# A change to a kernel

A Trainium2 kernel in raw Bass. Each change is traced through the code before it is run; then its result is given, and at the end why.

## The inputs

From the reference program:

~~~python
D_MODEL = 1024
BATCH = 1
SEQ = 256
DEPTH = 4
N_MIXERS = 3
HEAD_DIM = 64
PLE_DIM = 256
D_FF = 4 * D_MODEL
NORM_EPS = 1e-6
NEG_INF = -1e30
Q_BLOCK = 128
REL_BUCKETS = 32
REL_MAX_DIST = 128
REL_HEADS = D_MODEL // HEAD_DIM
DA_HEADS = D_MODEL // (2 * HEAD_DIM)
DA_IN = 3 * D_MODEL
NSA_HEADS = D_MODEL // HEAD_DIM
NSA_KV_GROUPS = 4
NSA_GROUP_SIZE = NSA_HEADS // NSA_KV_GROUPS
NSA_CMP_LEN = 32
NSA_CMP_STRIDE = 16
NSA_CMP_HIDDEN = 256
NSA_SEL_LEN = 64
NSA_TOP_N = 16
NSA_WINDOW = 512
NSA_Q_CHUNK = 64
NSA_FORCE_SCORE = 1e4
NSA_KV_DIM = NSA_KV_GROUPS * HEAD_DIM
NSA_IN = NSA_HEADS * HEAD_DIM + 6 * NSA_KV_DIM + 3 * NSA_HEADS
FOX_HEADS = D_MODEL // HEAD_DIM
FOX_IN = 3 * D_MODEL + FOX_HEADS
N_DA = (DEPTH + 2) // 3
N_NSA = (DEPTH + 1) // 3
N_FOX = DEPTH // 3
DEPTH_2 = 2
D_FF_2 = 2816
SSD_EXPAND = 2
SSD_D_INNER = SSD_EXPAND * D_MODEL
SSD_HEAD_DIM = 64
SSD_HEADS = SSD_D_INNER // SSD_HEAD_DIM
SSD_GROUPS = 4
SSD_HPG = SSD_HEADS // SSD_GROUPS
def setup_inputs(seed=0):
    out = dict(first_inputs(seed))
    for name, value in second_inputs(seed + 1).items():
        if name != "x":
            out[name + "_2"] = value
    return out
def setup_inputs(seed=0):
    import zlib
    import numpy as np
    out = dict(_drawn_inputs(seed))
    spreads = {}
    factors = {'da_subln': 2.905,
     'ln_ffn1_2': 8.0,
     'ln_mix_2': 7.162,
     'conv_b_2': 30.361,
     'd_skip_2': 28.112,
     'ssd_norm_2': 39.371,
     'q_lora_norm_2': 8.0,
     'kv_lora_norm_2': 8.0,
     'q_norm_2': 8.0,
     'k_norm_2': 8.0,
     'ln_ffn2_2': 8.0}
    for name, (base, spread) in spreads.items():
        noise = np.random.default_rng([zlib.crc32(name.encode()), seed]).standard_normal(out[name].shape)
        drawn = base * np.exp(spread * noise) if base else spread * noise
        out[name] = __import__('jax').numpy.asarray(drawn.astype(out[name].dtype))
    for name, factor in factors.items():
        out[name] = (out[name] * factor).astype(out[name].dtype)
    return out
~~~

## The kernel

This version passes the check below. Parts that the changes do not touch are left out, as marked.

~~~python
import math
from contextlib import ExitStack, contextmanager
import numpy as np
import concourse.bass as bass
from concourse import mybir
from concourse.alu_op_type import AluOpType as ALU
F32 = mybir.dt.float32
F32R = mybir.dt.float32r
I32 = mybir.dt.int32
ACT = mybir.ActivationFunctionType
AX = mybir.AxisListType
P = 128
D = 1024
S = 256
# ... lines 15 to 111 left out
def build(nc, d, out, stop=None):
    ctx = ExitStack()
    with ctx:
        sb = lambda n, s, dt=F32: ctx.enter_context(nc.sbuf_tensor(n, s, dt))
# ... lines 116 to 125 left out
        ident = sb("ident", [P, P])
# ... lines 127 to 133 left out
        ps = ctx.enter_context(nc.psum_tensor("ps", [P, 8, 512], F32))
# ... lines 135 to 150 left out
        s_d = sem("s_d")
# ... lines 152 to 228 left out
        s_qc = sem("s_qc")
# ... lines 230 to 262 left out
        bank = lambda b: ps[:, b, :].rearrange("p (g t) -> p g t", g=2)
# ... lines 264 to 282 left out
        def sp_wide(E, w, cols, kc=DC):
# ... lines 284 to 300 left out
        def sp_glu(E, w13, w2, between=None):
# ... lines 302 to 342 left out
        def pe_T(E, xa, xb, b0, s, cols=S, kc=DC, k0=0, first=True, final=True, width=S, between=None):
# ... lines 344 to 372 left out
        def pe_wide(E, b0, s, between=None):
# ... lines 374 to 388 left out
        def pe_pair(E, b0, s, after=None, xa=ah, xb=al, first=True, final=True, s2=None):
            n0, a0, l0 = pe_block(E, S, DC)
            n1, a1, l1 = pe_block(E, S, DC)
            for k in range(DC):
# ... lines 393 to 400 left out
                if after is not None:
                    after(k)
        def pe_rows(E, xa, xb, out, s, cols=512, kcs=(4, 4)):
# ... lines 404 to 420 left out
        def pe_sums(E, pair, pairs, b, at=0):
# ... lines 422 to 428 left out
        def pe_spread(E, b, s):
            E.eng.wait_ge(s_rt, E.next(s_rt))
            for q in range(NT):
                last = nc.tensor.matmul(ps[:, b, q * P:(q + 1) * P], r2[:, q:q + 1].to_broadcast([P, P]), ident[:, :], start=True, stop=True)
# ... lines 433 to 455 left out
        def act_square(E, pair, src, s=s_sq):
# ... lines 457 to 472 left out
        def act_normed(E, nch, b, oh, mid=0, hi=0):
            act_std(E, nch, b)
            for _ in range(mid):
# ... lines 476 to 479 left out
            for _ in range(hi):
                act_hi(E)
        def dve_normed(E, src, gcol, nch, b, oh, ol, mid=0, lo=0):
            dve_rstd(E)
            for _ in range(mid):
# ... lines 485 to 489 left out
            for c in range(nch):
                nc.vector.scalar_tensor_tensor(out=tn[:, c, :], in0=src[:, c, :], scalar=gcol(c), in1=ps[:, b, 0:S],
                                               op0=ALU.mult, op1=ALU.mult).then_inc(s_un, E.adds(s_un))
                if c:
                    low(c - 1)
            low(nch - 1)
            for _ in range(lo):
                dve_lo(E)
        def act_scaled(E, gcol, squares=True, his=(), chunks=range(DC), freed=False):
            for c in chunks:
                if freed:
                    E.eng.wait_ge(s_fr, E.next(s_fr))
                if c in his:
                    for _ in range(his[c]):
                        act_hi(E)
                E.eng.wait_ge(s_x, E.next(s_x))
                if gcol is None:
                    nc.scalar.activation(ah[:, c, :], xT[:, c, :], ACT.Copy).then_inc(s_oh, E.adds(s_oh))
                else:
                    nc.scalar.activation(ah[:, c, :], xT[:, c, :], ACT.Copy, scale=gcol(c)).then_inc(s_oh, E.adds(s_oh))
                if squares and c % 2:
                    act_square(E, c // 2, xT[:, c - 1:c + 1, :], s_qd if c < 6 else s_sq)
        def dve_scaled(E, gcol, c):
            E.eng.wait_ge(s_oh, E.next(s_oh))
            if gcol is None:
                nc.vector.tensor_tensor(al[:, c, :], xT[:, c, :], ah[:, c, :].bitcast(F32), ALU.subtract).then_inc(s_ol, E.adds(s_ol))
            else:
                nc.vector.scalar_tensor_tensor(out=al[:, c, :], in0=xT[:, c, :], scalar=gcol(c), in1=ah[:, c, :].bitcast(F32),
                                               op0=ALU.mult, op1=ALU.subtract).then_inc(s_ol, E.adds(s_ol))
        ssq = view(sm, 616, [P, NT, 2])
        def act_rows_post(E, gcol, squares, ahead):
            for _ in range(ahead):
                act_hi(E)
            def square(q, h):
                E.eng.wait_ge(s_mm, E.next(s_mm))
                nc.scalar.activation(sq[:, 4 * q + 2 * h:4 * q + 2 * h + 2, :], bank(4 + 2 * q + h), ACT.Square, accum_out=ssq[:, q, h:h + 1]).then_inc(s_yq, E.adds(s_yq))
            def root(q):
                E.eng.wait_ge(s_yh, E.next(s_yh))
                nc.scalar.activation(std[:, q:q + 1], std[:, q:q + 1], ACT.Sqrt, scale=1.0 / D, bias=epsc).then_inc(s_yd, E.adds(s_yd))
            def scaled(q):
                E.eng.wait_ge(s_yk, E.next(s_yk))
                nc.scalar.activation(orow[:, q, 0:512], ps[:, 4 + 2 * q, :], ACT.Copy, scale=r2[:, q:q + 1]).then_inc(s_ywa, E.adds(s_ywa))
            square(0, 0)
            square(0, 1)
            root(0)
            square(1, 0)
            scaled(0)
            square(1, 1)
            root(1)
            scaled(1)
            act_scaled(E, gcol, squares)
            act_hi(E)
        def dve_rows_post(E, post, gcol, ahead):
            for _ in range(ahead):
                dve_lo(E)
            for q in range(NT):
                E.eng.wait_ge(s_yq, E.next(s_yq, 2))
                nc.vector.tensor_tensor(std[:, q:q + 1], ssq[:, q, 0:1], ssq[:, q, 1:2], ALU.add).then_inc(s_yh, E.adds(s_yh))
                E.eng.wait_ge(s_yd, E.next(s_yd))
                nc.vector.reciprocal(r2[:, q:q + 1], std[:, q:q + 1]).then_inc(s_yk, E.adds(s_yk))
                E.eng.wait_ge(s_yk, E.sofar(s_yk))
                nc.vector.tensor_scalar(orow[:, q, 512:D], ps[:, 5 + 2 * q, :], r2[:, q:q + 1], None, ALU.mult).then_inc(s_ywd, E.adds(s_ywd))
            for c in range(DC):
                if c % 2 == 0:
                    E.eng.wait_ge(s_yt, E.next(s_yt))
                nc.vector.scalar_tensor_tensor(out=xT[:, c, :], in0=ps[:, 6 + c % 4 // 2, (c % 2) * S:(c % 2) * S + S], scalar=post(c), in1=xT[:, c, :],
                                               op0=ALU.mult, op1=ALU.add).then_inc(s_x, E.adds(s_x))
                if c:
                    dve_scaled(E, gcol, c - 1)
            dve_scaled(E, gcol, DC - 1)
            dve_lo(E)
        def pe_row_chunks(E, b):
            for c in (2 * b, 2 * b + 1):
                for q in range(NT):
                    o = ps[:, 6 + b % 2, (c % 2) * S + q * P:(c % 2) * S + (q + 1) * P]
                    last = nc.tensor.transpose(o, orow[:, q, c * P:(c + 1) * P], ident[:, :])
            last.then_inc(s_yt, E.adds(s_yt))
# ... lines 567 to 578 stand in the diff
        def pe_outs(E):
            for u in range(4):
                E.eng.wait_ge(s_ol, E.next(s_ol, 2))
                blk, a, b = pe_block(E, D, 2)
                for q in range(NT):
                    t = slice(q * P, (q + 1) * P)
                    for h in range(2):
                        for k in range(2):
                            w = slice(512 * h, 512 * h + 512)
                            last = mm3(ps[:, 4 + 2 * q + h, :], ah[:, 2 * u + k, t], al[:, 2 * u + k, t], a[:, k, w], b[:, k, w],
                                       u == 0 and k == 0, u == 3 and k == 1)
                        if u == 3 and (q, h) != (1, 1):
                            last.then_inc(s_mm, E.adds(s_mm))
                ends(E, blk, last, s_mm if u == 3 else s_wd)
        yps = ps[:, 4:8, :].rearrange("p b (g t) -> p (b g) t", g=2)
        N_MLP = F_MLP // S
        N_GLU = F_GLU // S
        def pe_down(E, u, n, s, after=None):
            E.eng.wait_ge(s_hl, E.next(s_hl))
            blk, a, b = pe_block(E, D, 2)
            for m in range(DC):
                for k in range(2):
                    c = slice(m * P, (m + 1) * P)
                    last = mm3(yps[:, m, :], a[:, k, c], b[:, k, c], hh[:, u % 4, k], hl[:, u % 4, k],
                               u == 0 and k == 0 and m % 2 == 0, u == n - 1 and k == 1 and m % 2 == 1)
                if m == DC - 1:
                    ends(E, blk, last, s if u == n - 1 else s_wd)
                elif u == n - 1 and m % 2:
                    last.then_inc(s, E.adds(s))
                if u == n - 1 and after is not None:
                    after(m)
        def pe_down_rows(E, u, n, s):
            E.eng.wait_ge(s_hl, E.next(s_hl))
            blk, a, b = pe_block(E, D, 2)
            for q in range(NT):
                t = slice(q * P, (q + 1) * P)
                for h in range(2):
                    for k in range(2):
                        w = slice(512 * h, 512 * h + 512)
                        last = mm3(ps[:, 4 + 2 * q + h, :], hh[:, u % 4, k, t], hl[:, u % 4, k, t], a[:, k, w], b[:, k, w],
                                   u == 0 and k == 0, u == n - 1 and k == 1)
                    if u == n - 1 and (q, h) != (1, 1):
                        last.then_inc(s, E.adds(s))
            ends(E, blk, last, s if u == n - 1 else s_wd)
        def pe_mlp(E):
            back, hs0 = E.n.get(s_hr, 0), E.n.get(s_hs, 0)
            def h(u, between=None):
                if u == 3:
                    E.eng.wait_ge(s_hr, back + 2)
                if u >= 4:
                    E.eng.wait_ge(s_hs, hs0 + u - 3)
                pe_wide(E, 2 - 2 * (u % 2), s_md, between)
            def spread():
                pe_spread(E, 7, s_rs)
            pe_rows_turned(E, 18)
            pe_pair(E, 0, s_md, lambda k: pe_rows_later(E, k))
            pe_added_sums(E, 7, 3)
            h(2, spread)
            E.eng.wait_ge(s_st, E.next(s_st))
            for u in range(N_MLP):
                if u == N_MLP - 1:
                    E.eng.wait_ge(s_hs, hs0 + N_MLP - 2)
                    pe_p_rows(E)
                pe_down_rows(E, u, N_MLP, s_mm)
                if u + 3 < N_MLP:
                    h(u + 3)
            E.skip(s_hr, N_MLP)
            E.skip(s_hs, N_MLP - 2)
        def act_mlp(E):
            act_hi(E)
            act_std(E, DC, 7)
            act_hi(E)
            E.skip(s_rs)
            for u in range(N_MLP):
                E.eng.wait_ge(s_hr, E.next(s_hr))
                nc.scalar.activation(hh[:, u % 4], rr[:, u % 2], ACT.Square).then_inc(s_hh, E.adds(s_hh))
                if u >= 2:
                    act_hi(E)
                if u >= 2 and u < N_MLP - 1:
                    act_hi(E)
                if u == N_MLP - 1:
                    act_p_rows(E)
                    act_hi(E)
                    act_hi(E)
        def dve_mlp(E):
            dve_rstd(E)
            dve_lo(E)
            dve_spread(E, 7)
            def relu(u):
                nc.vector.scalar_tensor_tensor(out=rr[:, u % 2], in0=bank(u) if u < 2 else rr[:, u % 2], scalar=0.0, in1=st[:, :].unsqueeze(1).to_broadcast([P, 2, S]),
                                               op0=ALU.max, op1=ALU.mult).then_inc(s_hr, E.adds(s_hr))
            for u in range(2):
                E.eng.wait_ge(s_md, E.next(s_md))
                relu(u)
            for u in range(N_MLP):
                if u >= 2:
                    dve_halves(E, 2 - 2 * (u % 2), rr[:, u % 2])
                    relu(u)
                    dve_lo(E)
                E.eng.wait_ge(s_hh, E.next(s_hh))
                nc.vector.tensor_tensor(rr[:, u % 2], rr[:, u % 2], rr[:, u % 2], ALU.mult).then_inc(s_d, E.adds(s_d))
                E.eng.wait_ge(s_d, E.sofar(s_d))
                nc.vector.tensor_tensor(hl[:, u % 4], rr[:, u % 2], hh[:, u % 4].bitcast(F32), ALU.subtract).then_inc(s_hl, E.adds(s_hl))
                if u == 0 or 2 <= u < N_MLP - 1:
                    dve_lo(E)
                if u == N_MLP - 1:
                    dve_p_rows(E)
                    dve_lo(E)
                    dve_lo(E)
        def pe_p_rows(E):
            E.eng.wait_ge(s_p, E.next(s_p, 16))
            for c in range(2):
                for q in range(NT):
                    last = nc.tensor.transpose(bank(0)[:, c, q * P:(q + 1) * P], prow[:, q, c * P:(c + 1) * P], ident[:, :])
            last.then_inc(s_pt0, E.adds(s_pt0))
        def act_p_rows(E):
            E.eng.wait_ge(s_pt0, E.next(s_pt0))
            nc.scalar.activation(pT[:, :, :], bank(0), ACT.Copy).then_inc(s_pth, E.adds(s_pth))
        def dve_p_rows(E):
            E.eng.wait_ge(s_pth, E.next(s_pth))
            nc.vector.tensor_tensor(pTl[:, :, :], bank(0), pT[:, :, :].bitcast(F32), ALU.subtract).then_inc(s_ptl, E.adds(s_ptl))
        def pe_ple(E):
            E.eng.wait_ge(s_ptl, E.next(s_ptl))
            n, a, b = pe_block(E, D, 2)
            for m in range(DC):
                c = slice(m * P, (m + 1) * P)
                for k in range(2):
                    last = mm3(bank(m // 2)[:, m % 2, :], a[:, k, c], b[:, k, c], pT[:, k], pTl[:, k], k == 0, k == 1)
                if m == DC - 1:
                    ends(E, n, last, s_md)
                elif m % 2:
                    last.then_inc(s_md, E.adds(s_md))
            pe_rows_turned(E)
            pe_pair(E, 4, s_mm, lambda k: pe_rows_later(E, k))
            E.skip(s_sg, 4)
            pe_T(E, ah, al, 6, s_mm)
            pe_freeing(E, 7, s_mm)
        def act_ple(E, gcol):
            act_hi(E)
            def gate(j):
                E.eng.wait_ge(s_mm, E.next(s_mm))
                nc.scalar.activation(sg[:, 2 * j:2 * j + 2, :], bank(4 + j), ACT.Tanh, scale=0.5).then_inc(s_sg, E.adds(s_sg))
            gate(0)
            gate(1)
            act_hi(E)
            act_hi(E)
            gate(2)
            act_hi(E)
            act_scaled(E, gcol, chunks=range(0, 4), freed=True)
            gate(3)
            act_scaled(E, gcol, chunks=range(4, DC - 1), freed=True)
            act_scaled(E, gcol, chunks=range(DC - 1, DC))
            act_hi(E)
        def dve_ple(E, gcol):
            dve_lo(E)
            def add(j):
                w = sg[:, 2 * j:2 * j + 2, :]
                E.eng.wait_ge(s_md, E.next(s_md))
                E.eng.wait_ge(s_sg, E.next(s_sg))
                nc.vector.scalar_tensor_tensor(out=w, in0=w, scalar=1.0, in1=bank(j), op0=ALU.add, op1=ALU.mult).then_inc(s_d, E.adds(s_d))
                E.eng.wait_ge(s_d, E.sofar(s_d))
                x = xT[:, 2 * j:2 * j + 2, :]
                nc.vector.scalar_tensor_tensor(out=x, in0=w, scalar=0.5, in1=x, op0=ALU.mult, op1=ALU.add).then_inc(s_x, E.adds(s_x, 2))
            add(0)
            add(1)
            dve_lo(E)
            add(2)
            dve_lo(E)
            for c in range(4):
                dve_scaled(E, gcol, c)
            add(3)
            for c in range(4, DC):
                dve_scaled(E, gcol, c)
            dve_lo(E)
            dve_lo(E)
        tg = view(ar, 12288, [P, 2, 2, S])
        gr = view(ar, 13312, [P, 2, 2, S])
        fin = view(ar, 4096, [P, NT, D])
        ROWS = ((0, 0, 4), (0, 1, 5), (1, 0, 6), (1, 1, 4))
        def pe_x_rows(E, i):
            q, h, b = ROWS[i]
            if i == 3:
                E.eng.wait_ge(s_xt, 1)
            for c in range(4):
                last = nc.tensor.transpose(ps[:, b, c * P:(c + 1) * P], xT[:, 4 * h + c, q * P:(q + 1) * P], ident[:, :])
            last.then_inc(s_xr, E.adds(s_xr))
        def act_x_rows(E, i):
            q, h, b = ROWS[i]
            E.eng.wait_ge(s_xr, E.next(s_xr))
            nc.scalar.activation(fin[:, q, 512 * h:512 * h + 512], ps[:, b, :], ACT.Copy).then_inc(s_xt, E.adds(s_xt))
        def dve_fin(E):
            E.eng.wait_ge(s_xt, 4)
            for q, h, _ in ROWS:
                f = fin[:, q, 512 * h:512 * h + 512]
                E.eng.wait_ge(s_dn, E.next(s_dn))
                nc.vector.scalar_tensor_tensor(out=f, in0=ps[:, 4 + 2 * q + h, :], scalar=0.5, in1=f, op0=ALU.mult, op1=ALU.add).then_inc(s_fin, E.adds(s_fin))
        def sp_fin(E):
            rows = out[0].rearrange("(q p) n -> q p n", p=P)
            for i, (q, h, _) in enumerate(ROWS):
                E.eng.wait_ge(s_fin, i + 1)
                E.eng.dma_start(rows[q, :, 512 * h:512 * h + 512], fin[:, q, 512 * h:512 * h + 512]).then_inc(s_out, 16)
            E.eng.wait_ge(s_out, 16 * 4)
        def pe_glu(E, s_up, final=False):
            base, tgs, hs0 = E.n.get(s_hr, 0), E.n.get(s_tg, 0), E.n.get(s_hs, 0)
            def h(u, between=None):
                if u >= 2:
                    E.eng.wait_ge(s_hs, hs0 + 2 * u - 3)
                pe_wide(E, 2, s_md, between)
                if u >= 2:
                    E.eng.wait_ge(s_hs, hs0 + 2 * u - 2)
                else:
                    E.eng.wait_ge(s_tg, tgs + 1)
                    E.eng.wait_ge(s_hr, base + 1)
# ... lines 792 to 815 left out
            for b in range(4):
                if b == 2:
                    E.eng.wait_ge(s_ywd, E.next(s_ywd, 2))
                for c in (2 * b, 2 * b + 1):
                    for q in range(NT):
                        o = ps[:, b, (c % 2) * S + q * P:(c % 2) * S + (q + 1) * P]
                        last = nc.tensor.transpose(o, orow[:, q, c * P:(c + 1) * P], ident[:, :])
                last.then_inc(s_yt, E.adds(s_yt))
        def act_glu(E, final=False):
# ... lines 825 to 883 left out
        def dve_added(E, scale, gcol=None, los=(0, 0, 0, 1), s=s_x, ready=s_md, b0=4):
            for b in range(4):
# ... lines 886 to 894 left out
                for _ in range(los[b]):
# ... lines 896 to 904 left out
        def pe_attention(E, n, score, value, wide, last=None):
# ... lines 906 to 913 left out
            def turn(j):
# ... lines 915 to 917 left out
                for c in range(2):
                    for t in range(3):
                        mm = nc.tensor.transpose(ps[:, 4 + c, t * P:(t + 1) * P], scb[:, j % 2, c, t * P:(t + 1) * P], ident[:, :])
# ... lines 921 to 947 left out
        def pe_strip(E, kind, b, m, blk, s=s_mm):
# ... lines 949 to 958 left out
        def act_strip(E, kind, i, b, rooted="k"):
# ... lines 960 to 988 left out
        def pe_attention_strips(E, score, value, wide, evicted, scd, rooted="k", last=None):
            n, e, pc, od = 8, *(E.n.get(s, 0) for s in (s_e, s_pc, s_od))
            order = FIRST + LATER
            def turn(j):
# ... lines 993 to 995 left out
                for c in range(2):
                    for t in range(3):
                        mm = nc.tensor.transpose(ps[:, 4 + c, t * P:(t + 1) * P], scb[:, j % 2, c, t * P:(t + 1) * P], ident[:, :])
# ... lines 999 to 1040 left out
        def act_attention(E, n, squares=False, strips=False, rooted="k"):
# ... lines 1042 to 1076 left out
        def dve_attention(E, n, kind, table, wide=64, strips=False):
# ... lines 1078 to 1126 left out
            for j in range(n):
# ... lines 1128 to 1138 left out
                if strips:
                    for _ in AHEAD[j - 1] if j else FIRST[3:]:
# ... lines 1141 to 1153 left out
        def pe_turn_bank(E, b, src):
            for c in (2 * b, 2 * b + 1):
                for q in range(NT):
                    o = ps[:, b, (c % 2) * S + q * P:(c % 2) * S + (q + 1) * P]
                    last = nc.tensor.transpose(o, src[:, q, c * P:(c + 1) * P], ident[:, :])
            last.then_inc(s_tp, E.adds(s_tp))
        def pe_turn(E, src, ready, step=0):
# ... lines 1161 to 1178 left out
        def act_turn(E, scale=1.0, oh=None):
# ... lines 1180 to 1186 left out
        def dve_turn(E, scale=1.0, oh=None, ol=None):
# ... lines 1188 to 1206 left out
        packs, at = [], 0
# ... lines 1208 to 1222 left out
        def act_first(E):
            e = E.eng
            e.dma_start(ident[:, :], d["c_ident"]).then_inc(s_in, 16)
# ... lines 1226 to 1261 left out
        def pe_start(E):
            E.eng.wait_ge(s_g, E.next(s_g))
            for _ in range(10):
                nc.tensor.matmul(ps[:, 1, 0:P], ones[:, :], ones[:, :], start=True, stop=True)
            E.eng.wait_ge(s_in, n_in)
            for b in range(4):
                for c in (2 * b, 2 * b + 1):
                    for q in range(NT):
                        o = ps[:, 4 + b, (c % 2) * S + q * P:(c % 2) * S + (q + 1) * P]
                        last = nc.tensor.transpose(o, xrow[:, q, c * P:(c + 1) * P], ident[:, :])
                last.then_inc(s_tp, E.adds(s_tp))
            nc.tensor.transpose(ps[:, 2, 0:P], grow[:, :], ident[:, :]).then_inc(s_tp, E.adds(s_tp))
            E.eng.wait_ge(s_gn, n_gn)
            nc.tensor.transpose(ps[:, 3, 0:n2], g2row[0:n2, :], ident[0:n2, 0:n2]).then_inc(s_tp, E.adds(s_tp))
# ... lines 1276 to 1308 left out
        def dve_start(E, gcol):
# ... lines 1310 to 1319 left out
            for _ in range(3):
# ... lines 1321 to 1334 left out
        def sp_qkv(E, w, between=None, narrow=None):
# ... lines 1336 to 1343 left out
        def pe_first(E, b, s=s_mm):
# ... lines 1345 to 1355 left out
        def pe_da(E, layer):
# ... lines 1357 to 1382 left out
            pe_held(32, 7)
# ... lines 1384 to 1468 left out
        def dve_fox(E):
            nc.vector.tensor_tensor(fpk, ident[:, 0:16:2], ident[:, 32:48:2], ALU.add).then_inc(s_d, E.adds(s_d))
            for at in (65, 97):
                E.eng.wait_ge(s_d, E.sofar(s_d))
                nc.vector.tensor_tensor(fpk, fpk, ident[:, at:at + 16:2], ALU.add).then_inc(s_d, E.adds(s_d))
# ... lines 1474 to 1503 left out
            for _ in range(2):
# ... lines 1505 to 1538 left out
        def pe_nsa(E):
# ... lines 1540 to 1563 left out
            for n in range(2):
                for m in range(2):
                    last = nc.tensor.transpose(ps[:, n, 64 * m:64 * m + 60], gur[0:60, n, m * P:(m + 1) * P], ident[0:60, 0:60])
# ... lines 1567 to 1594 left out
            for q in range(NT):
# ... lines 1596 to 1600 left out
                for g in range(4):
                    last = nc.tensor.transpose(ps[:, 5, g * P:(g + 1) * P], pc[:, q * 16 + 4 * g:q * 16 + 4 * g + 4, :].rearrange("p h n -> p (h n)"), ident[:, :])
# ... lines 1603 to 1686 left out
        def dve_nsa(E):
# ... lines 1688 to 1694 left out
            for _ in range(2):
# ... lines 1696 to 1709 left out
            for _ in range(8):
# ... lines 1711 to 1856 left out
        def pe_turnq(E, u):
            for i, b in enumerate(TB[u % 2]):
                for c in range(2):
                    for q in range(NT):
                        k = (2 * i + c) * P
                        last = nc.tensor.transpose(ps[:, b, c * S + q * P:c * S + (q + 1) * P], xs[:, q, u, k:k + P], ident[:, :])
                last.then_inc(s_tp, E.adds(s_tp))
        def act_turnq(E, layer, u):
            norm = gg("ssd_norm_2", layer, 16)
            if u >= 2:
                E.eng.wait_ge(*read_q[layer, u - 2])
            for i, b in enumerate(TB[u % 2]):
                E.eng.wait_ge(s_tp, E.next(s_tp))
                for c in range(2):
                    last = nc.scalar.activation(bhq[u % 2][:, 2 * i + c, :], bank(b)[:, c, :], ACT.Copy, scale=norm(4 * u + 2 * i + c))
                last.then_inc(s_uh, E.adds(s_uh))
        def dve_turnq(E, layer, u):
            norm = gg("ssd_norm_2", layer, 16)
            for i, b in enumerate(TB[u % 2]):
                E.eng.wait_ge(s_uh, E.next(s_uh))
                for c in range(2):
                    last = nc.vector.scalar_tensor_tensor(out=blq[u % 2][:, 2 * i + c, :], in0=bank(b)[:, c, :], scalar=norm(4 * u + 2 * i + c),
                                                          in1=bhq[u % 2][:, 2 * i + c, :].bitcast(F32), op0=ALU.mult, op1=ALU.subtract)
                last.then_inc(s_ol, E.adds(s_ol, 2))
        def pe_ssd(E, layer):
            four, eight, dt = 4 * layer, 8 * layer, 9 * layer
            E.eng.wait_ge(s_small, E.next(s_small, n_small))
            nc.tensor.transpose(ps[:, 6, 0:120], crow[0:120, :], ident[0:120, 0:120]).then_inc(s_tp, E.adds(s_tp))
            cin0, xs0 = E.n.get(s_cin, 0), E.n.get(s_xs, 0)
            def x_rows(s):
                E.eng.wait_ge(s_mix, E.next(s_mix))
                if s >= 2:
                    E.eng.wait_ge(s_xs, xs0 + s - 1)
                for q in range(NT):
                    for c in range(2):
                        last = nc.tensor.transpose(ps[:, 5 + s % 2, q * S + c * P:q * S + (c + 1) * P], cout[:, s % 4, c, q * P:(q + 1) * P], ident[:, :])
                last.then_inc(s_tp, E.adds(s_tp))
            def decay_rows():
                E.eng.wait_ge(s_dt, dt + 5)
                for g in range(4):
                    nc.tensor.transpose(ps[:, 7, g * P:(g + 1) * P], bct[:, 0, g, 0:P], ident[:, :])
                for n, src in enumerate((dn[0:32, 0:P], dn[0:32, P:S], wsT[0:32, 0:P], eaT[0:32, 0:P])):
                    nc.tensor.transpose(ps[:, 6, S + 32 * n:S + 32 * n + 32], src, ident[0:32, 0:32])
                nc.tensor.matmul(ps[:, 6, 0:S], pick[0:32, :], acT[0:32, :], start=True, stop=True).then_inc(s_dt, 1)
            def z_half(i):
                n, a, b = pe_block(E, 512, 4)
                for q in range(NT):
                    for k in range(4):
                        t = slice(q * P, (q + 1) * P)
                        last = mm3(ps[:, q, :], ah[:, 4 * i + k, t], al[:, 4 * i + k, t], a[:, k, :], b[:, k, :], i == 0 and k == 0, i == 1 and k == 3)
                    if i == 1 and q == 0:
                        last.then_inc(s_mm, E.adds(s_mm))
                ends(E, n, last, s_mm if i else s_wd)
            def products(g):
                for q in range(NT):
                    t = slice(q * P, (q + 1) * P)
                    last = nc.tensor.matmul(ps[:, 2, t], bct[:, 0, g, t], bct[:, 1, g, t], start=True, stop=True)
                last.then_inc(s_cb, 1)
            def exponents(g, q):
                half = slice(64 * (g // 2), 64 * (g // 2) + 64)
                if q:
                    E.eng.wait_ge(s_mn, eight + 2 * g + 1)
                for n in range(2):
                    last = nc.tensor.matmul(ps[:, 3 + n, :], stq[half, g % 2, q, :], am[half, q, 4 * n:4 * n + 4, :].rearrange("p h t -> p (h t)"), start=True, stop=True)
                last.then_inc(s_dq, 1)
            def inside(g, q):
                E.eng.wait_ge(s_eb, eight + 2 * g + q + 1)
                if g:
                    E.eng.wait_ge(s_ya, eight + 2 * (g - 1) + q + 1)
                else:
                    E.eng.wait_ge(s_xs, xs0 + 7 + q)
                for h in range(8):
                    last = nc.tensor.matmul(ps[:, 5 + q, 64 * h:64 * h + 64], ee[:, q, h, :], xdt[:, q, h, :], start=True, stop=True)
                last.then_inc(s_y, 1)
            pe_pair(E, 0, s_mm)
            pe_narrow(E, 32, 8, ah, al, 7, s_mm)
            for i in range(2, 12):
                if i >= 4:
# ... lines 1935 to 1945 stand in the diff
                    E.eng.wait_ge(s_zg, eight + 2 * g)
                    z_half(0)
                    exponents(g, 1)
                    z_half(1)
                else:
                    E.eng.wait_ge(s_cin, cin0 + 10)
                    z_half(0)
                    E.eng.wait_ge(s_cin, cin0 + 12)
                    E.eng.wait_ge(s_dt, dt + 9)
                    products(0)
                    exponents(0, 0)
                    x_rows(6)
                    z_half(1)
                    exponents(0, 1)
                    x_rows(7)
                E.eng.wait_ge(s_xd, four + g + 1)
                if g:
                    E.eng.wait_ge(s_yr, four + g)
                nc.tensor.matmul(ps[:, 7, :], brow2[:, g, :], xdw.rearrange("p h n -> p (h n)"), start=True, stop=True).then_inc(s_sp, 1)
                inside(g, 0)
                E.eng.wait_ge(s_mn, eight + 2 * g + 2)
                if g < 3:
                    pe_T(E, ah, al, 4, s_mm)
                else:
                    pe_narrow(E, 64, 8, ah, al, 4, s_mm)
                    E.eng.wait_ge(s_gt, eight + 2)
                    E.eng.wait_ge(s_eb, eight + 8)
                    pe_turnq(E, 0)
                E.eng.wait_ge(s_sv, four + g + 1)
                nc.tensor.matmul(ps[:, 7, :], bct[:, 1, g, P:S], stt[:, :], start=True, stop=True).then_inc(s_yo, 1)
                inside(g, 1)
                if g < 3:
                    products(g + 1)
                    E.skip(s_ev)
                    E.eng.wait_ge(s_ev, E.sofar(s_ev))
                    exponents(g + 1, 0)
                else:
                    E.eng.wait_ge(s_gt, eight + 4)
                    E.eng.wait_ge(s_zg, eight + 8)
                    pe_turnq(E, 1)
            E.skip(s_ev)
            E.skip(s_cin, 12)
            E.skip(s_xs, 8)
            E.eng.wait_ge(s_ev, E.sofar(s_ev))
            pe_held(36, 4)
            E.eng.wait_ge(s_ya, eight + 8)
            for u in range(4):
                for b in range(2):
                    if u == 0 and b:
                        E.eng.wait_ge(s_yr, four + 4)
                    n, wa, wb = pe_block(E, 512, 4)
                    for k in range(4):
                        if b == 0:
                            E.eng.wait_ge(s_ol, E.next(s_ol))
                        for m in range(4):
                            c = slice(m * P, (m + 1) * P)
                            last = mm3(yps[:, 4 * b + m, :], wa[:, k, c], wb[:, k, c], bhq[u % 2][:, k], blq[u % 2][:, k],
                                       u == 0 and k == 0 and m % 2 == 0, u == 3 and k == 3 and m % 2 == 1)
                            if u == 3 and k == 3 and m == 1:
                                last.then_inc(s_md, E.adds(s_md))
                    ends(E, n, last, s_md if u == 3 else s_wd)
                    if u == 3 and b == 0:
                        E.eng.wait_ge(s_rt, E.next(s_rt))
                        for j, o in enumerate((ps[:, 3, 0:S], ps[:, 3, S:], ps[:, 2, S:])):
                            for q in range(NT):
                                last = nc.tensor.matmul(o[:, q * P:(q + 1) * P], nrm[:, 2 * j + q:2 * j + q + 1].to_broadcast([P, P]), ident[:, :], start=True, stop=True)
                        last.then_inc(s_rs, E.adds(s_rs))
                read_q[layer, u] = read[n]
                if u < 2:
                    E.eng.wait_ge(s_gt, eight + 2 * u + 6)
                    pe_turnq(E, u + 2)
                if u == 2:
                    E.eng.wait_ge(s_sq, E.next(s_sq, 2))
                    for at, nch, src in ((0, 2, sqk), (2, 4, sqq)):
                        for c in range(nch):
                            for q in range(NT):
                                last = nc.tensor.matmul(ps[:, 3, at + q:at + q + 1], src[:, c, q * P:(q + 1) * P], ones[:, 0:1],
                                                        start=at == 0 and c == 0 and q == 0, stop=at == 2 and c == 3 and q == 1)
                    last.then_inc(s_ss, E.adds(s_ss))
                    for q in range(NT):
                        last = nc.tensor.transpose(ps[:, 2, 64 * q:64 * q + 64], krT[0:64, q * P:(q + 1) * P], ident[0:64, 0:64])
# ... lines 2027 to 2321 left out
        def pe_mla(E, layer):
# ... lines 2323 to 2331 left out
                        if b:
                            E.eng.wait_ge(s_ev, ev + i + 1)
                        elif i == 2:
                            E.eng.wait_ge(s_st, E.next(s_st))
                        for k in range(2):
                            last = mm3(ps[:, i, :], ckh[:, k, t], ckl[:, k, t], wa[:, k, 512 * h:512 * h + 512], wb[:, k, 512 * h:512 * h + 512], k == 0, k == 1)
                        if i < 3:
                            last.then_inc(s_mm, E.adds(s_mm))
                ends(E, n, last, s_mm)
            for b in range(4):
                E.eng.wait_ge(s_ev, ev + 4 + b + 1)
                pe_T(E, ah, al, b, s_mm)
            E.skip(s_ev, 8)
            E.skip(s_sg, 4)
            E.skip(s_gd, 4)
            E.eng.wait_ge(s_ol, E.next(s_ol, 4))
            E.eng.wait_ge(s_kc, kc + 5)
            E.eng.wait_ge(s_sg, sg + 2)
            ev += 8
            for b in range(2):
                for j in (2 * b, 2 * b + 1):
                    for q in range(NT):
                        last = nc.tensor.transpose(ps[:, b, (j % 2) * S + q * P:(j % 2) * S + (q + 1) * P],
                                                   rb[:, q, 2 * j:2 * j + 2, :].rearrange("p h n -> p (h n)"), ident[:, :])
                last.then_inc(s_tp, E.adds(s_tp))
            for b in range(4):
                E.eng.wait_ge(s_gd, eight + b + 1)
                for h in (2 * b, 2 * b + 1):
                    for q in range(NT):
                        last = nc.tensor.transpose(ps[:, 4 + b, (h % 2) * S + q * P:(h % 2) * S + (q + 1) * P], rows[:, q, h, :], ident[:, :])
                last.then_inc(s_tp, E.adds(s_tp))
            E.eng.wait_ge(s_sg, sg + 4)
            pe_rows(E, cqh, cql, lambda q: ps[:, 2 + q, :], s_mm, kcs=(4,))
            E.eng.wait_ge(s_ev, ev + 2)
            pe_T(E, cqh, cql, 0, s_mm, cols=512, kc=4)
            E.eng.wait_ge(s_ev, ev + 4)
            pe_T(E, cqh, cql, 4, s_mm, cols=512, kc=4)
            E.eng.wait_ge(s_ev, ev + 6)
            E.eng.wait_ge(s_qc, qc + 3)
            for b, at in ((0, 3), (1, 6)):
                for j in (2 * b, 2 * b + 1):
                    for q in range(NT):
                        last = nc.tensor.transpose(ps[:, at, (j % 2) * S + q * P:(j % 2) * S + (q + 1) * P],
                                                   rb[:, q, 2 * j:2 * j + 2, :].rearrange("p h n -> p (h n)"), ident[:, :])
                last.then_inc(s_tp, E.adds(s_tp))
            E.eng.wait_ge(s_sq, E.next(s_sq, 4))
            for q in range(NT):
                for h in range(8):
                    last = nc.tensor.matmul(ps[:, 2, 8 * q + h:8 * q + h + 1], sqn[:, h, q * P:(q + 1) * P], ones[:, 0:1], start=q == 0 and h == 0, stop=q == 1 and h == 7)
            last.then_inc(s_qc, 1)
            E.skip(s_ev, 12)
            scd, e, pc, od, sg = (E.n.get(s, 0) for s in (s_scd, s_e, s_pc, s_od, s_sg))
            def scores(j):
                if j >= 2:
                    E.eng.wait_ge(s_scd, scd + j - 1)
                for c in range(2):
                    for q, (a, b) in enumerate(COLS):
                        mm = score_mla(j, c, slice(q * P, (q + 1) * P), slice(0, b - a), ps[:, 2 * (j % 2) + c, a:b])
                mm.then_inc(s_sc, E.adds(s_sc))
            def turn(j):
                E.eng.wait_ge(s_e, e + j + 1)
                for c in range(2):
                    for t in range(3):
                        mm = nc.tensor.transpose(ps[:, 4 + c, t * P:(t + 1) * P], scb[:, j % 2, c, t * P:(t + 1) * P], ident[:, :])
                mm.then_inc(s_pt, E.adds(s_pt))
            def values(j):
                E.eng.wait_ge(s_pc, pc + j + 1)
                if j:
                    E.eng.wait_ge(s_od, od + j)
                for c in range(2):
                    o = ps[:, 6, c * S:(c + 1) * S]
                    nc.tensor.matmul(o[:, 0:P], ptb[0][:, c, 0:P], vm[:, 0, j, c, :], start=True, stop=True)
                    nc.tensor.matmul(o[:, P:S], ptb[0][:, c, P:2 * P], vm[:, 0, j, c, :], start=True, stop=False)
                    mm = nc.tensor.matmul(o[:, P:S], ptb[0][:, c, 2 * P:], vm[:, 1, j, c, :], start=False, stop=True)
                mm.then_inc(s_o, E.adds(s_o))
            def gate(j):
                if j:
# ... lines 2409 to 2414 stand in the diff
            scores(1)
            gate(1)
            turn(0)
            scores(2)
            values(0)
            turn(1)
            scores(3)
            values(1)
            gate(2)
            turn(2)
            values(2)
            turn(3)
            gate(3)
            values(3)
            E.eng.wait_ge(s_od, od + 3)
            for b in range(3):
# ... lines 2431 to 2436 stand in the diff
            pe_T(E, ah, al, 6, s_md)
            E.eng.wait_ge(s_sg, E.sofar(s_sg))
            pe_T(E, ah, al, 7, s_md)
            E.skip(s_gd, 4)
            pe_pair(E, 4, s_md, xa=bh, xb=bl)
            pe_T(E, bh, bl, 6, s_md)
            pe_T(E, bh, bl, 7, s_md)
        def act_mla(E, layer, gcol):
            kc, qc, eight = 5 * layer, 6 * layer, 8 * layer
            for b in range(2):
                for q in range(NT):
                    for n in range(2):
                        E.eng.wait_ge(s_mm, E.next(s_mm))
                        src = ps[:, 2 * q + n, :].rearrange("p (h a n) -> p h a n", h=2, a=2)
                        j = 2 * b + n
                        nc.scalar.activation(ksq[:, q, 2 * j:2 * j + 2, :], src[:, :, 0, :], ACT.Square)
                        last = nc.scalar.activation(rows[:, q, 2 * j:2 * j + 2, :], src[:, :, 0, :], ACT.Copy)
                        if q and n:
                            last.then_inc(s_kc, 1)
                        nc.scalar.activation(vm[:, q, j], src[:, :, 1, :], ACT.Copy).then_inc(s_ev, E.adds(s_ev))
                act_hi(E)
            E.eng.wait_ge(s_kc, kc + 3)
            nc.scalar.activation(kn[:, :, :], kn[:, :, :], ACT.Sqrt, scale=1.0 / 192, bias=epsc).then_inc(s_kc, 1)
            for b in range(4):
                if b >= 2:
                    E.eng.wait_ge(s_gd, eight + b - 1)
                E.eng.wait_ge(s_mm, E.next(s_mm))
                nc.scalar.activation(ge1[:, b % 2], bank(b), ACT.Tanh, scale=0.5).then_inc(s_sg, E.adds(s_sg))
                act_hi(E)
            for b in range(2):
                E.eng.wait_ge(s_tp, E.next(s_tp))
                nc.scalar.activation(qkr[:, 2 * b:2 * b + 2, 1, :], bank(b), ACT.Copy).then_inc(s_ev, E.adds(s_ev))
            for b in range(4):
                E.eng.wait_ge(s_tp, E.next(s_tp))
                nc.scalar.activation(qkn[:, 2 * b:2 * b + 2, 1, :], bank(4 + b), ACT.Copy, scale=gqk).then_inc(s_ev, E.adds(s_ev))
            E.eng.wait_ge(s_gd, eight + 4)
            for q in range(NT):
                E.eng.wait_ge(s_mm, E.next(s_mm))
                nc.scalar.activation(qrsq[:, q], ps[:, 2 + q, :].rearrange("p (h n) -> p h n", n=64), ACT.Square).then_inc(s_qc, 1)
            act_hi(E)
            for b, at in enumerate((0, 1, 4, 5)):
                E.eng.wait_ge(s_mm, E.next(s_mm))
                nc.scalar.activation(sqn[:, 2 * b:2 * b + 2, :], bank(at), ACT.Square).then_inc(s_sq, E.adds(s_sq))
                nc.scalar.activation(qkn[:, 2 * b:2 * b + 2, 0, :], bank(at), ACT.Copy).then_inc(s_ev, E.adds(s_ev))
                if b % 2:
                    act_hi(E)
            for b, at in ((0, 3), (1, 6)):
                E.eng.wait_ge(s_tp, E.next(s_tp))
                nc.scalar.activation(qkr[:, 2 * b:2 * b + 2, 0, :], bank(at), ACT.Copy).then_inc(s_ev, E.adds(s_ev))
            E.eng.wait_ge(s_qc, qc + 5)
            nc.scalar.activation(rq[:, :], rq[:, :], ACT.Sqrt, bias=e192).then_inc(s_qc, 1)
            def gate(b):
                E.eng.wait_ge(s_mm, E.next(s_mm))
                nc.scalar.activation(ge2[b][:, :, :], bank(7), ACT.Tanh, scale=0.5).then_inc(s_sg, E.adds(s_sg))
                act_hi(E)
            def exps(j):
                E.eng.wait_ge(s_mx, E.next(s_mx))
                for c in range(2):
                    for q, (a, b) in enumerate(COLS):
                        x = scb[:, j % 2, c, a:b]
                        act = nc.scalar.activation(x, x, ACT.Exp, bias=nm[:, j % 2, c, q:q + 1], accum_out=sums[:, j % 3, c, q:q + 1])
                act.then_inc(s_e, E.adds(s_e))
            def probs():
                E.eng.wait_ge(s_pt, E.next(s_pt))
                nc.scalar.activation(ptb[0][:, :, :], ps[:, 4:6, 0:384], ACT.Copy).then_inc(s_pc, E.adds(s_pc))
            def turned(b):
                E.eng.wait_ge(s_tp, E.next(s_tp))
                for c in (2 * b, 2 * b + 1):
                    last = nc.scalar.activation(ah[:, c, :], bank(b)[:, c % 2, :], ACT.Copy)
                last.then_inc(s_uh, E.adds(s_uh))
            gate(0)
            exps(0)
            exps(1)
            gate(1)
            probs()
            exps(2)
            probs()
            exps(3)
# ... lines 2515 to 2520 left out
            for _ in range(2):
# ... lines 2522 to 2593 left out
        def dve_mla(E, layer, gcol):
# ... lines 2595 to 2616 left out
            for _ in range(3):
# ... lines 2618 to 2665 left out
            for _ in range(2):
# ... lines 2667 to 2724 left out
        def _(eng):
# ... lines 2726 to 2740 left out
        def _(eng):
# ... lines 2742 to 2746 left out
            for _ in range(2 * DEPTH2):
                pool_added(E, 3)
        @block.tensor
        def _(eng):
# ... lines 2751 to 2767 left out
        def _(eng):
# ... lines 2769 to 2790 left out
        def _(eng):
# ... lines 2792 to 2794 left out
            for layer in range(DEPTH):
                if layer % 3 == 0:
# ... lines 2797 to 2802 left out
                    for _ in range(2):
# ... lines 2804 to 2842 left out
~~~

## The check

Each version is built for the chip and then run in the instruction-level simulator with its race detector on. The run must end, and the outputs must be finite and agree with the reference within bounds. A version can fail by a data race, a semaphore race, a deadlock, NaN or inf, wrong values, a read of memory that it has not written, or a refusal by the build. The simulator fills memory that was never written with NaN and refuses most reads of bytes that still belong to an earlier tile.

## Change 1, to the kernel above

~~~diff
--- before.py
+++ after.py
@@ -567,12 +567,16 @@
         def pe_held(n, b):
             for _ in range(n):
                 nc.tensor.matmul(ps[:, b, 0:S], ah[:, 0, 0:P], ah[:, 0], start=True, stop=True)
+        def pe_held_ident(n, b, at=0):
+            for _ in range(n):
+                nc.tensor.matmul(ps[:, b, at:at + P], ident[:, :], ident[:, :], start=True, stop=True)
         def pe_rows_turned(E, held=0):
             pe_held(held, 0)
             E.eng.wait_ge(s_ywa, E.next(s_ywa, 2))
             E.eng.wait_ge(s_ywd, E.next(s_ywd, 2))
             for b in range(2):
                 pe_row_chunks(E, b)
+            pe_held_ident(6, 0)
         def pe_rows_later(E, k):
             if k in (1, 3):
                 pe_row_chunks(E, 2 + k // 2)
@@ -1935,11 +1939,15 @@
                     E.eng.wait_ge(s_cin, cin0 + i - 3)
                 pe_T(E, ah, al, i % 4, s_mm)
                 if i == 5:
+                    pe_held(26, 4)
                     decay_rows()
                 if i == 8:
                     E.eng.wait_ge(s_dt, dt + 8)
+                if i >= 10:
+                    pe_held(18, 4)
                 if i >= 7:
                     x_rows(i - 7)
+            pe_held(34, 4)
             x_rows(5)
             for g in range(4):
                 if g:
@@ -2409,6 +2417,7 @@
                     E.eng.wait_ge(s_sg, sg + j)
                 pe_T(E, ah, al, 7, s_mm)
             gate(0)
+            pe_held_ident(10, 2, S)
             E.eng.wait_ge(s_ev, E.sofar(s_ev))
             scores(0)
             E.eng.wait_ge(s_qc, qc + 5)
@@ -2431,6 +2440,7 @@
                 pe_turn_bank(E, b, orow)
             for s in (s_scd, s_e, s_pc, s_od, s_sg):
                 E.skip(s, 4)
+            pe_held_ident(12, 4)
             E.eng.wait_ge(s_od, E.sofar(s_od))
             pe_turn_bank(E, 3, orow)
             pe_pair(E, 4, s_md)
~~~

### Trace

1. The hunks in order.
 - Hunk 1 adds `pe_held_ident`, which writes `ps[:, b, at:at + P]` from `ident`. It also appends `pe_held_ident(6, 0)` to `pe_rows_turned`: bank 0, columns 0:128, no semaphore.
 - Hunk 2 (`pe_ssd`) adds `pe_held(26, 4)` at i == 5, `pe_held(18, 4)` at i = 10 and 11, and `pe_held(34, 4)` after the loop: bank 4, columns 0:256.
 - Hunk 3 (`pe_mla`, after `gate(0)`) adds bank 2, columns 256:384.
 - Hunk 4 (`pe_mla`, before the last `s_od` wait) adds bank 4, columns 0:128.

2. Operands. `ident` is [128, 128] F32 in SBUF, loaded under `s_in` before `pe_start` passes `n_in`. Each output is 512 bytes per partition inside one bank. TensorE reading SBUF and writing PSUM is legal, so no build fault shows.

3. Hunk 1 in `pe_mlp`: does bank 0 hold anything there? `pe_rows_turned(E, 18)` first runs `pe_held(18, 0)` into columns 0:256 of the same bank. The row chunks then go to banks 6 and 7, the six new matmuls write bank 0, and `pe_pair(E, 0, s_md, ...)` begins a fresh result there. No result lies in bank 0 between the old filler and the pair, so this caller is closed.

4. Hunk 1 in `pe_ple`: the call is `pe_rows_turned(E)`, held = 0, so bank 0 was untouched before. Just above it, `last = mm3(bank(m // 2)[:, m % 2, :], ...)` runs for m = 0..7. m = 0 fills bank 0 columns 0:256, m = 1 fills columns 256:512, and m = 7 ends in bank 3. `s_md` rises once per bank. The new six then overwrite bank 0 columns 0:128 with ident.T @ ident, that is channel chunk 0, tokens 0..127.

5. Has the vector engine read bank 0 by then? `add(0)` waits on `s_md` and then on `s_sg`, and reads `in1=bank(j)` with j = 0. That `s_sg` comes from `gate(0)` in `act_ple`, which waits for `s_mm` and reads bank 4. Bank 4 is filled by `pe_pair(E, 4, s_mm, ...)`, issued after `pe_rows_turned`. The Trainium skill's TensorE page says matmuls start and complete in program order. So the fillers finish, then the pair, then the tanh, then `add(0)`. The read always follows the overwrite, through a complete semaphore chain. This is ordered, hence no race, and the data is wrong on every schedule.

6. The size of it: `w = (tanh + 1) * bank(0)` now uses 1 on the diagonal and 0 elsewhere for a 128 by 128 block, in place of the per-layer embedding product. `x = 0.5 * w + x` carries that into xT chunk 0. All values stay finite. Nothing rewrites bank 0 between: the pair goes to banks from 4, `pe_T` to 6, and `pe_freeing(E, 7, s_mm)` names 7. The `mm3` high/low splitting suggests a bound near fp32, so this error should exceed it.

7. Hunk 2. The loop's `pe_T` writes bank i % 4, so 0..3. `x_rows` uses 5 and 6, `decay_rows` 6 and 7, and the `pe_narrow` before the loop 7. The first printed result in bank 4 is `exponents(0, 0)` (3 + n, n = 1), issued after the 34 fillers. `ah[:, 0]` is still live because `z_half` reads `ah` later. Readers of an earlier bank 4 result in left-out lines cannot be checked; the printed uses leave no conflict.

8. Hunk 3. Bank 2 columns 0:16 hold the sums that end with `last.then_inc(s_qc, 1)`. `s_qc` reaching qc + 5 guards only from `scores(1)` on, the old first writer of bank 2. The new writes precede that wait, so can they meet a reader of columns 0:16? The bytes are disjoint, with offset S = 256, but the bank is shared, and the skill's PSUM page calls simultaneous access by two engines a collision. No printed wait separates them, although all of `gate(0)` runs between. The reader's lines are left out, so this is a possible conflict only.

9. Hunk 4. `values(3)` has waited for `s_pc` at pc + 4, so ScalarE finished its copy of banks 4 and 5 after `turn(3)`. The next writer is `pe_pair(E, 4, s_md)`, which starts afresh. That closes bank 4.

10. Weighing. The overwrite of bank 0 in `pe_ple` is certain on every schedule and ordered, and it produces finite wrong numbers. The bank 2 sharing depends on timing. The forecast is that the run ends and the comparison with the reference fails.

Verdict before the run: it gives wrong values (chance of passing: 4 in 100).

### Result

The version failed with a data race.

~~~text
PsumBankConflict: PSUM bank conflict (core 0): PE WRITE(ps) and the earlier DVE READ(ps) both use PSUM bank 2, partitions 0-31, and nothing orders them: the earlier instruction is DVE instruction #1694 and engine PE is only synchronized with DVE instructions through #1689.
Prior Instruction I-28263 : DVE TensorTensor wait:S[s_d]>=420 out=[dt.float32@sm_set+338:[[652, 128], [1, 16]]] in=[dt.float32@ps_set+1024:[[4096, 128], [1, 16]], dt.float32@sm_set+322:[[652, 128], [1, 16]]] op=AluOpType.add  update:S[s_qc]++1
Current Instruction I-14413 :  PE Matmult out=[dt.float32@ps_set+1280:[[4096, 128], [1, 128]]] in=[dt.float32@ident_set:[[128, 128], [1, 128]], dt.float32@ident_set:[[128, 128], [1, 128]]] start_tensor_calc=True stop_tensor_calc=True tile_size=(128, 128) tile_position=(0, 0) 
~~~

## Trying a fix

Step 8: hunk 3's `Matmult` at ps+1280 (bank 2, column 256) is unordered with DVE #1694's read at ps+1024; PE knows DVE through #1689. The filler needs a released bank: bank 0, covered by the fourth `s_sq`. Steps 4-6 separately require moving hunk 1 off bank 0.

~~~diff
--- before.py
+++ after.py
@@ -577,5 +577,5 @@
             for b in range(2):
                 pe_row_chunks(E, b)
-            pe_held_ident(6, 0)
+            pe_held_ident(6, 4)
         def pe_rows_later(E, k):
             if k in (1, 3):
@@ -2418,5 +2418,5 @@
                 pe_T(E, ah, al, 7, s_mm)
             gate(0)
-            pe_held_ident(10, 2, S)
+            pe_held_ident(10, 0, S)
             E.eng.wait_ge(s_ev, E.sofar(s_ev))
             scores(0)
~~~

In `pe_mla`, ScalarE's copy of bank 0 precedes the fourth `s_sq` that PE awaited, and `scores(0)` starts afresh there. In `pe_rows_turned`, the `s_ywa` and `s_ywd` waits cover bank 4's printed readers; the pair in `pe_ple` and `pe_down_rows` in `pe_mlp` later overwrite it. No semaphore count changes. Left-out readers of bank 0, or of bank 4 in `pe_ssd`, remain the risk, but a pass is likely. Chance of passing: 87 in 100.

The patched version passed the check.

The pass confirms that the bank 2 conflict is gone and that bank 4 serves both printed callers of `pe_rows_turned`; no chip run was made. The patch cures the fault, adds no wait and keeps all six and all ten fillers. The move from bank 2 was not run alone, so no run shows the wrong values from bank 0. Bank 2 after the `qc + 5` wait, before `scores(1)`, would also be ordered.

## Why change 1 failed

The Trainium skill's PSUM page decides the case: accesses of different engines must be ordered by bank × quadrant, not by address. Before the change, `E.eng.wait_ge(s_qc, qc + 5)` protected bank 2, because `scores(0)` uses banks 0 and 1 and `scores(1)` is the first to reach banks 2 and 3. By that page a chip that overlapped the two accesses would raise `PSUM_COLLISION`, and the read could return wrong data.

The trace in hindsight. Steps 8 and 10 went wrong. Step 8 found the pair of accesses and the wait that came too late, then called it "a possible conflict only"; step 10 ranked it below the overwrite as something that "depends on timing". The detector needs only a missing order, and here it stopped the run before outputs were compared.

The reader could be placed from printed lines. PE waits for `qc + 3`, the sums raise `s_qc` to `qc + 4`, and `act_mla` waits for `qc + 5` before the `Sqrt` of `rq`. A consumer of the sums would give that fifth count, as the message's `update:S[s_qc]++1` on the reader confirms, and PE's printed wait for it stands just before `scores(1)`, after the fillers.

The overwrite of bank 0 in `pe_ple` (steps 4 to 6) follows from the printed lines, but no run shows it alone. The patched version lacks it, since those fillers now go to bank 4. Step 6's bound "near fp32" was assumed. Step 2's 512 bytes fits only `pe_held_ident`; each `pe_held` of hunk 2 writes 256 columns, which is 1,024 bytes per partition.

To carry over. When filler matmuls are added to a PSUM bank, find the wait that orders PE after the bank's last reader or writer on another engine and check that the filler comes after it; disjoint columns in the same bank and quadrants do not help. A missing order is enough for the race detector, and it can stop a run before wrong outputs are compared.
